# A change to a kernel

A Trainium2 kernel in raw Bass. Each change is traced through the code before it is run; then its result is given, and at the end why.

## The inputs

From the reference program:

~~~python
D_MODEL = 1024
BATCH = 1
SEQ = 256
DEPTH = 2
HEAD_DIM = 64
Q_BLOCK = 128
ROPE_THETA = 10000.0
NORM_EPS = 1e-6
NEG_INF = -1e30
MACARON_WEIGHT = 0.5
FFN_DIM = 2816
MEM_LEN = 256
XA_HEADS = 4
XA_HEAD_DIM = D_MODEL // XA_HEADS
MLA_HEADS = 4
MLA_Q_LORA = 192
MLA_KV_LORA = 128
MLA_NOPE_DIM = 64
MLA_ROPE_DIM = 32
MLA_V_DIM = 64
NSA_HEADS = 4
NSA_CMP_LEN = 32
NSA_CMP_STRIDE = 16
NSA_CMP_HIDDEN = 256
NSA_SEL_LEN = 64
NSA_SEL_BLOCKS = 8
NSA_SEL_Q_BLOCK = 64
NSA_WINDOW = 256
NSA_FORCE_SCORE = 1e4
FOX_HEADS = 4
S5_WIDTH = 256
S5_GROUP = 16
S5_GROUPS = S5_WIDTH // S5_GROUP
S5_STATE = 64
S5_DT_MIN = 1e-3
S5_DT_MAX = 1e-1
N_MIXERS = 4
GROUP_WIDTH = 256
MIX_WIDTH = N_MIXERS * GROUP_WIDTH
MLA_IN = MLA_Q_LORA + MLA_KV_LORA + MLA_ROPE_DIM
NSA_IN = NSA_HEADS * HEAD_DIM + 6 * HEAD_DIM + 3 * NSA_HEADS
FOX_IN = 3 * FOX_HEADS * HEAD_DIM + FOX_HEADS
S5_IN = S5_WIDTH
IN_WIDTH = MLA_IN + NSA_IN + FOX_IN + S5_IN
~~~

The reference program's inputs, by name, type and shape:

~~~text
x: float32 [1, 256, 1024]
mem: float32 [1, 256, 1024]
ffn1_pre_g: float32 [2, 1024]
ffn1_w_gate: float32 [2, 1024, 2816]
ffn1_w_up: float32 [2, 1024, 2816]
ffn1_w_down: float32 [2, 2816, 1024]
ffn1_post_g: float32 [2, 1024]
mix_pre_g: float32 [2, 1024]
mix_w_in: float32 [2, 1024, 2032]
mla_q_norm_g: float32 [2, 192]
mla_w_uq: float32 [2, 192, 384]
mla_kv_norm_g: float32 [2, 128]
mla_w_ukv: float32 [2, 128, 512]
nsa_cmp_pos: float32 [2, 2, 32, 64]
nsa_phi_w1: float32 [2, 2, 2048, 256]
nsa_phi_b1: float32 [2, 2, 256]
nsa_phi_w2: float32 [2, 2, 256, 64]
nsa_gate_b: float32 [2, 12]
fox_f_b: float32 [2, 4]
s5_lambda_re: float32 [2, 16, 64]
s5_lambda_im: float32 [2, 16, 64]
s5_log_dt: float32 [2, 16]
s5_b_re: float32 [2, 16, 64, 16]
s5_b_im: float32 [2, 16, 64, 16]
s5_c_re: float32 [2, 16, 16, 64]
s5_c_im: float32 [2, 16, 16, 64]
s5_d: float32 [2, 16, 16]
s5_glu_w: float32 [2, 256, 256]
s5_glu_b: float32 [2, 256]
mix_group_g: float32 [2, 4, 256]
mix_w_out: float32 [2, 1024, 1024]
mix_post_g: float32 [2, 1024]
xa_pre_g: float32 [2, 1024]
xa_mem_g: float32 [2, 1024]
xa_w_q: float32 [2, 1024, 1024]
xa_w_kv: float32 [2, 1024, 2048]
xa_w_o: float32 [2, 1024, 1024]
xa_post_g: float32 [2, 1024]
ffn2_pre_g: float32 [2, 1024]
ffn2_w_gate: float32 [2, 1024, 2816]
ffn2_w_up: float32 [2, 1024, 2816]
ffn2_w_down: float32 [2, 2816, 1024]
ffn2_post_g: float32 [2, 1024]
~~~

## The kernel

This version passes the check below. Parts that the changes do not touch are left out, as marked.

~~~python
from contextlib import ExitStack
import numpy as np
import concourse.bass as bass
from concourse import mybir
F32 = mybir.dt.float32
F32R = mybir.dt.float32r
ALU = mybir.AluOpType
ACT = mybir.ActivationFunctionType
AX = mybir.AxisListType
DEPTH, S, D, F = 2, 256, 1024, 2816
P = 128
TT = S // P
KT = D // P
UC = 256
UNIT = KT * UC
FU = F // UC
H, HD = 4, 64
MLA_D, MLA_R, MLA_Q, MLA_KV = 96, 32, 192, 128
QK_T = 96
CMP_LEN, CMP_STRIDE = 32, 16
NC_CMP = (S - CMP_LEN) // CMP_STRIDE + 1
CMP_KT = CMP_LEN * HD // P
# ... lines 23 to 25 left out
CH = 4
NCH = S // CH
# ... lines 28 to 35 left out
N_IN = len(IN_UNITS)
IN_W = [sum(b - a for a, b in u) for u in IN_UNITS]
M_PHI = N_IN + 1
KV_UNITS = [N_IN, *range(M_PHI + 4, M_PHI + 11)]
KV_BANK = [1, 1, 3, 1, 0, 1, 0, 1]
M_OUT = M_PHI + 11
M_Q = M_OUT + 4
M_O = M_Q + 4
N_MID = M_O + 4
# ... lines 45 to 58 stand in the diff
    global _at
    _at += n
    return _at - n
C_FFN1, C_MIX, C_XA, C_MEM, C_FFN2, C_GRP = (_cols(KT) for _ in range(6))
C_GLUB, C_PHIB, C_QN, C_KVN = _cols(2), _cols(4), _cols(2), _cols(1)
C_LR, C_LI, C_LDT = (_cols(PAIRS) for _ in range(3))
C_POS, C_GB, C_FB = _cols(2 * CMP_KT), _cols(3 * H), _cols(H)
NCOL = _at
_at = 0
W_UQ, W_UKV, W_GLU, W_PHI2 = _cols(2 * H * MLA_D), _cols(H * 128), _cols(2 * 256), _cols(4 * HD)
W_BR, W_BI, W_CR, W_CI, W_D = (_cols(PAIRS * C2) for _ in range(5))
NMAT = _at
_at = 0
# ... lines 72 to 78 stand in the diff
    p, c = np.arange(P)[:, None], np.arange(P)[None, :]
    k[:, K_ID:K_ID + P] = p == c
    k[:, K_ONE:K_ONE + P] = 1.0
    k[:, K_TRI:K_TRI + P] = p <= c
    k[:, K_MASK:K_MASK + P] = np.where(c <= p, 0.0, NEG)
    end = np.arange(NC_CMP) * CMP_STRIDE + CMP_LEN - 1
# ... lines 85 to 88 left out
    seen = np.arange(S)[:, None] >= end[None, :]
    tokens(K_CNEG, np.where(seen, 0.0, NEG))
    tokens(K_C01, seen.astype(np.float32))
    for cc, ss, dim in ((K_NCC, K_NSS, HD), (K_MCC, K_MSS, MLA_R)):
        inv = np.float32(1.0) / (np.float32(10000.0) ** (np.arange(0, dim, 2, dtype=np.float32) / np.float32(dim)))
        ang = np.arange(S, dtype=np.float32)[:, None] * inv[None, :].astype(np.float32)
        tokens(cc, np.tile(np.cos(ang), (1, 2)))
# ... lines 96 to 101 stand in the diff
    return k
def program(nc, x, memory, weights, cols, mats, post, consts, out, mem_scratch):
    ctx = ExitStack()
    with ctx:
        def sb(name, n, dt=F32):
            return ctx.enter_context(nc.sbuf_tensor(name, [P, n], dt))
        raw = [sb(f"raw{s}", UNIT) for s in range(SLOTS)]
        w_hi = [sb(f"w_hi{s}", UNIT, F32R) for s in range(SLOTS)]
        w_lo = [sb(f"w_lo{s}", UNIT, F32R) for s in range(SLOTS)]
        x_hi = sb("x_hi", KT * S, F32R)
        x_lo = sb("x_lo", KT * S, F32R)
        hid_hi = sb("hid_hi", 2 * S, F32R)
        hid_lo = sb("hid_lo", 2 * S, F32R)
# ... lines 115 to 119 left out
        con = sb("con", NCONST)
# ... lines 121 to 134 left out
        def bank(b, n=1):
            return PS[:, b * 512:(b + n) * 512]
        def v3(ap_, how_, **kw):
            return ap_.rearrange(how_, **kw)
        ident = con[:, K_ID:K_ID + P]
        ones = con[:, K_ONE:K_ONE + P]
        tri = con[:, K_TRI:K_TRI + P]
        mask = con[:, K_MASK:K_MASK + P]
# ... lines 143 to 145 left out
        xh3 = v3(x_hi[:, :], "p (k s) -> p k s", k=KT)
        xl3 = v3(x_lo[:, :], "p (k s) -> p k s", k=KT)
# ... lines 148 to 160 left out
        bl = v3(zone[:, 7696:8176], "p (j k n) -> p j k n", j=2, k=CMP_KT)
# ... lines 162 to 164 left out
        s_w = [v3(qk_a[:, i * 1024:(i + 1) * 1024], "p (g j c) -> p g j c", g=PAIRS, j=CH) for i in range(2)]
        s_lb = v3(zone[:, 0:2048], "p (i g n) -> p i g n", i=2, g=PAIRS)
        s_b4 = [v3(zone[:, i * 1024:(i + 1) * 1024], "p (g n) -> p g n", g=PAIRS) for i in range(2)]
        s_t0 = v3(zone[:, 2048:3072], "p (g r c) -> p g r c", g=PAIRS, r=CH)
        s_cs = [v3(zone[:, 3072 + i * 512:3584 + i * 512], "p (g q) -> p g q", g=PAIRS) for i in range(2)]
        s_c = [v3(zone[:, 4096 + i * 1280:5376 + i * 1280], "p (g j c) -> p g j c", g=PAIRS, j=CH + 1)
# ... lines 171 to 175 left out
        xk = v3(zone[:, 0:2048], "p (k s) -> p k s", k=KT)
# ... lines 177 to 179 left out
        xq = v3(proj[:, 0:2048], "p (k s) -> p k s", k=KT)
# ... lines 181 to 185 left out
        rows_of_t = v3(PS[:, 4 * 512:], "p (k s) -> p k s", k=KT)
# ... lines 187 to 192 left out
        dt_, lrdt, th, kk8, tt8, r4 = (sm(8) for _ in range(6))
        magj, csj, snj, arj, aij, narj, naij, laj = (sm(40) for _ in range(8))
        krd, kid, t8a, t8b, den, rden = (sm(8) for _ in range(6))
# ... lines 196 to 211 left out
        ss_y = [stat(2 * TT) for _ in range(4)]
        ss_eps = [stat(TT) for _ in range(4)]
        def grp(a, lo, hi, every=1):
            return v3(a[N_GRP], "p (t q) -> p t q", t=TT)[:, :, lo:hi:every]
        mx, nb, rc, cumt = (stat(8) for _ in range(4))
        s5_r = stat(TT)
        f_a, f_b2 = v3(stat(8), "p (t h) -> p t h", t=TT), v3(stat(8), "p (t h) -> p t h", t=TT)
# ... lines 219 to 224 stand in the diff
            sem[name], growth[name] = ctx.enter_context(nc.semaphore(name)), per_layer
            return name
        def bc(ap, dim, n):
# ... lines 228 to 235 stand in the diff
                y_part=12, y_sq=16, h_sq=8, mla_sq=1, grp_sq=2, var_done=3, rstd_done=19, xt_ready=32, row_scale=3, row_scale_kept=3,
                x_hi_done=52, x_split=52, h_done=16,
                scaled=2 * FU, tanh_done=2 * FU, gated=2 * FU, gate_out=2 * FU, hid_done=2 * FU, hid_hi_done=2 * FU, hid_split=2 * FU,
                dt_done=1, expo_ready=1, ang_ready=1, trig_done=1, s5_c_done=1, s5_w_done=1,
                proj_done=N_IN, s5_us=1, s5_u_dve=1, s5_t=1, s5_lb_act=1, s5_lb_dve=1, s5_k=1, s5_kd=1,
# ... lines 241 to 247 stand in the diff
                fox_one=1, fox_x=1, fox_e=1, fox_ln=1, fox_lf=1, fox_cum=1, fox_nc=1, fox_ct=1,
                fox_tq=1, fox_tk=1, fox_qt=1, fox_kt=1,
                att_s=4, att_max=4, att_exp=4, att_t=4, att_tc_act=4, att_tc_dve=4, att_pv=4, att_out=4,
                grp_xn=2, grp_t=3, xkv_done=8, xq_done=4, xs=4, xmax=4, xexp=4, xp=4, xt=4, xtc=4, xo=4, xoc=4,
        ).items():
            signal(name, n)
        CREDIT = {"hid_done": 1, "gated": 1, **{n: 1 for n in unit_done + split_done}, "h_done": 4}
# ... lines 255 to 269 left out
            def at(self, name, n):
                return sem[name], self.l * growth[name] + n + CREDIT.get(name, 0)
# ... lines 272 to 275 left out
                if self.name == "pool":
                    self.e.sem_inc(pool_held)
            def end(self):
                assert self.name not in own_steps or self.k == own_steps[self.name], (self.name, self.k)
# ... lines 280 to 288 stand in the diff
        FI_F1, FI_MIX, FI_MEM, FI_MO, FI_XA, FI_XO, FI_F2 = range(7)
        MO_ORDER = [6, 7, 0, 1, 4, 5, 2, 3]
        PRE = [(N_PF1, FI_F1, C_FFN1), (N_PM, FI_MIX, C_MIX), (N_PX, FI_XA, C_XA), (N_PF2, FI_F2, C_FFN2)]
# ... lines 292 to 296 left out
        Y_DONE = [(unit_done[s_], n_ + 1) for s_, n_, _ in (ffn_base(0)[3], mid(M_OUT + 3), mid(M_O + 3), ffn_base(1)[3])]
# ... lines 298 to 311 left out
        x_f = v3(x_hi[:, :].bitcast(F32), "p (k s) -> p k s", k=KT)
        hid_f = hid_hi[:, :].bitcast(F32)
        w_f = [w[:, :].bitcast(F32) for w in w_hi]
        block = ctx.enter_context(nc.Block())
        @block.sync
        def _(sp):
            sp.dma_start(h3[:, 0], x[0:P, :]).then_inc(x_in[0], 16)
            sp.dma_start(con[:, :], consts).then_inc(s_con, 16)
            sp.dma_start(h3[:, 1], x[P:2 * P, :]).then_inc(x_in[1], 16)
            sp.dma_start(pcol[:, :], cols[0]).then_inc(s_first, 16)
            for l in range(DEPTH):
                E = Engine(sp, "sp", l)
                def load(s, unit):
                    sp.dma_start(raw[s][:, :], weights[l * N_UNITS + unit]).then_inc(sem[raw_in[s]], 16)
                def ffn_loads(f):
                    base = f * (3 * FU + N_MID)
                    (g_, _, g0), (u_, _, u0), (d_, _, d0), (z_, _, z0) = ffn_base(f)
                    sp.wait_ge(*E.at(split_done[g_], g0))
                    load(g_, base)
                    sp.wait_ge(*E.at(split_done[u_], u0))
                    load(u_, base + 1)
                    if l == 0 and f == 0:
                        sp.dma_start(mem3, memory.rearrange("(t p) d -> p t d", p=P)).then_inc(s_mem, 16)
                        sp.dma_start(pmat[:, :], mats[0]).then_inc(s_pmat, 16)
                    with sp.Fori(1, FU) as i:
                        sp.wait_ge(*E.at(split_done[g_], g0 + i))
                        load(g_, base + i * 3 - 1)
                        sp.wait_ge(*E.at(split_done[u_], u0 + i))
                        load(u_, base + i * 3)
                        sp.wait_ge(*E.at(split_done[d_], d0 - 1 + i))
                        load(d_, base + i * 3 + 1)
                    sp.wait_ge(*E.at(split_done[z_], z0))
                    load(z_, base + 3 * FU - 1)
# ... lines 345 to 354 stand in the diff
                for q in range(2):
                    sp.wait_ge(sem["h_done"], DEPTH * growth["h_done"] + CREDIT["h_done"] - 4 + 2 * t + q + 1)
                    sp.dma_start(out[t * P:(t + 1) * P, q * 512:(q + 1) * 512],
                                 h3[:, t, q * 512:(q + 1) * 512]).then_inc(out_stored, 16)
            sp.wait_ge(out_stored, 32 * TT)
        @block.gpsimd
        def _(pool):
# ... lines 362 to 368 left out
            half = con[:, K_HALF:K_HALF + 1]
            minus1 = con[:, K_HALF + 1:K_HALF + 2]
            for l in range(DEPTH):
                E = Engine(pool, "pool", l)
                def row_rstd(p):
                    n = PRE[p][0]
                    for t in range(TT):
# ... lines 376 to 379 left out
                        g.tensor_tensor(rstd[n][:, c_], ss[n][:, c_], half, ALU.pow).then_inc(sem["rstd_done"], 1)
                def y_rstd(q):
                    n = POST[q]
                    for t in range(TT):
# ... lines 384 to 387 left out
                        g.tensor_tensor(rstd[n][:, c_], ss_eps[q][:, c_], half, ALU.pow).then_inc(sem["rstd_done"], 1)
                def norm_rstd(k, ss_, rstd_):
                    pool.wait_ge(*E.at("var_done", k + 1))
                    pool.sem_inc(pool_held)
                    h_ = half if len(ss_.shape) == 2 else half.unsqueeze(2)
                    g.tensor_tensor(rstd_, ss_, h_.to_broadcast(list(ss_.shape)), ALU.pow).then_inc(sem["rstd_done"], 1)
                def tt(o, a, b, op):
                    E.step(g.tensor_tensor(o, a, b, op))
                def ts(o, a, s1, op0, s2=None, op1=ALU.bypass):
                    E.step(g.tensor_scalar(o, a, s1, s2, op0, op1))
                def reduce_angle(a, k, t):
                    ts(k, a, 0.15915494309189535, ALU.mult)
                    ts(k, k, 12582912.0, ALU.add)
                    ts(k, k, 12582912.0, ALU.subtract)
                    for part in (6.28125, 1.9350051879882812e-3, 3.0199159819567e-7):
                        ts(t, k, part, ALU.mult)
                        tt(a, a, t, ALU.subtract)
                row_rstd(0)
                if l == 0:
                    pool.wait_ge(b_var, 1)
                    g.tensor_tensor(rstd[N_QM], ss[N_QM], half.to_broadcast([P, 2]), ALU.pow).then_inc(b_rstd, 1)
# ... lines 409 to 414 left out
                powers = con[:, K_MJ:K_MJ + CH + 1]
                def gj(a, w=CH + 1):
                    return v3(a, "p (g j) -> p g j", j=w)
                g.tensor_tensor(gj(laj), bc(lrdt, 2, CH + 1), bc(powers, 1, PAIRS), ALU.mult).then_inc(sem["expo_ready"], 1)
# ... lines 419 to 497 left out
                pool.tensor_copy(vn[:, 1, :, 0:HD], pr3[:, :, I_VW:I_VW + HD]).then_inc(sem["nsa_v"], 1)
                pool.wait_ge(*E.at("nsa_v", 1))
# ... lines 500 to 507 left out
                g.tensor_tensor(s5_r, s5_r, half.to_broadcast([P, TT]), ALU.pow).then_inc(sem["s5_rstd"], 1)
# ... lines 509 to 517 left out
        def _(act):
            a = nc.scalar
            act.wait_ge(s_con, 16)
            for l in range(DEPTH):
                E, N = Engine(act, "act", l), Engine(act, "act", l + 1)
                def split(s, n, ns, w=UC):
                    act.wait_ge(*E.at(unit_done[s], n))
                    act.wait_ge(*E.at(raw_in[s], n * 16 + 16))
                    o, i = (v3(x_[:, :], "p (k n) -> p k n", n=UC)[:, :, 0:w] for x_ in (w_hi[s], raw[s]))
                    a.activation(o, i, ACT.Copy).then_inc(sem[hi_done[s]], 1)
                def next_split(s):
                    act.wait_ge(*N.at(unit_done[s], 0))
                    act.wait_ge(*N.at(raw_in[s], 16))
                    a.activation(w_hi[s][:, :], raw[s][:, :], ACT.Copy).then_inc(sem[hi_done[s]], 1)
                def split_mid(m):
                    s, n, ns = mid(m)
                    split(s, n, ns, IN_W[m] if m < N_IN else UC)
# ... lines 535 to 553 left out
                def fill_hi(p):
                    n, fi, gc = PRE[p]
                    for k in range(KT):
                        act.wait_ge(*E.at("xt_ready", 8 * p + k + 1))
                        a.activation(xh3[:, k], row_tile(p, k), ACT.Copy, scale=pcol[:, gc + k:gc + k + 1]).then_inc(sem["x_hi_done"], 1)
                def ffn_piece(f, i, last):
                    (g_, g, gs), (u_, u, us), (d_, d, ds), _ = ffn_base(f)
                    if not isinstance(i, int) or i > 0:
                        split(d_, d - 1 + i, ds - 1 + i)
                        act.wait_ge(*E.at(unit_done[d_], d - 1 + i))
                        act.wait_ge(*E.at("hid_done", f * FU + i))
                        a.activation(hid_hi[:, :], f_hid, ACT.Copy).then_inc(sem["hid_hi_done"], 1)
# ... lines 566 to 571 left out
                def ffn_tail(f):
                    _, (u_, u, _), _, (z_, z, zs) = ffn_base(f)
                    split(z_, z, zs)
                    act.wait_ge(*E.at(unit_done[u_], u + FU))
                    act.wait_ge(*E.at("hid_done", f * FU + FU))
                    a.activation(x_hi[:, 0:2 * S], f_hid, ACT.Copy).then_inc(sem["hid_hi_done"], 1)
# ... lines 578 to 597 left out
                if l == 0:
                    act.wait_ge(b_t, 1)
                    a.activation(zone[:, 0:2048], PS[:, 0:4 * 512], ACT.Copy).then_inc(b_tc, 1)
# ... lines 601 to 626 left out
                def evac(m):
                    s, n, _ = mid(m)
                    act.wait_ge(*E.at(unit_done[s], n + 1))
# ... lines 630 to 664 left out
                a.activation(zone[:, 0:1024], bank(4, 2),
                                 ACT.Copy).then_inc(sem["s5_lb_act"], 1)
# ... lines 667 to 678 left out
                a.activation(ckv_t, bank(7)[:, 0:S], ACT.Copy, scale=pcol[:, C_KVN:C_KVN + 1]).then_inc(sem["mla_t1c"], 1)
# ... lines 680 to 686 left out
                a.activation(vm[:, :, :, 0:HD], kvp[:, :, :, HD:2 * HD], ACT.Copy).then_inc(sem["mla_nope"], 1)
# ... lines 688 to 693 left out
                a.activation(s_tmp[0], bank(4), ACT.Copy).then_inc(sem["s5_yc"], 1)
                act.wait_ge(*E.at("mla_t2", 1))
                a.activation(qk_a[0:MLA_D, 0:H * S], bank(2, 2)[0:MLA_D], ACT.Copy).then_inc(sem["mla_qt"], 1)
# ... lines 697 to 707 left out
                def attention_t(g):
                    act.wait_ge(*E.at("att_t", POS[g] + 1))
                    a.activation(probs_t[:, 0:512], bank(5), ACT.Copy).then_inc(sem["att_tc_act"], 1)
                def evac_kv(m):
                    s, n, _ = mid(m)
                    q = KV_UNITS.index(m)
                    act.wait_ge(*E.at(unit_done[s], n + 1))
                    if q == 4:
                        act.wait_ge(*E.at("x_split", FILL[FI_MEM] + KT))
                    if q < 4:
                        i = a.activation(zone[:, q * 512:(q + 1) * 512], bank(KV_BANK[q]), ACT.Copy)
                    else:
                        i = a.activation(xv[:, :, (q - 4) * UC:(q - 3) * UC],
                                         v3(bank(KV_BANK[q]), "p (t n) -> p t n", t=TT), ACT.Copy)
# ... lines 722 to 728 left out
                y_to = v3(work[:, 0:512], "p (i q r) -> p i q r", i=2, r=CH)
                for r in range(2):
                    for q in range(4):
                        i = a.activation(y_to[32 * q:32 * q + 32, :, :, r], g_from[32 * r:32 * r + 32, q],
                                         ACT.Copy, scale=0.5)
# ... lines 734 to 741 left out
                for k in range(KT):
                    a.activation(xh3[:, k], zone[:, 2048 + k * S:2048 + (k + 1) * S], ACT.Copy,
                                     scale=pcol[:, C_MEM + k:C_MEM + k + 1]).then_inc(sem["x_hi_done"], 1)
                act.wait_ge(*E.at("nsa_t", 1))
                a.activation(kc2[0:HD, :], bank(6)[0:HD], ACT.Copy).then_inc(sem["nsa_kc"], 1)
                a.activation(nsa_q[0:HD, :], bank(2, 2)[0:HD], ACT.Copy).then_inc(sem["nsa_tc_act"], 1)
                act.wait_ge(*E.at("s5_z", 1))
                for i_ in range(2):
                    i = a.activation(s_tmp[1][:, i_ * S:(i_ + 1) * S], bank(5)[:, i_ * S:(i_ + 1) * S], ACT.Tanh,
                                     scale=0.5, bias=half_b[:, i_:i_ + 1])
# ... lines 752 to 766 stand in the diff
                split_mid(16)
                evac_kv(14)
                attention_t(3)
                act.wait_ge(*E.at("phi_x", 1))
                a.activation(v3(hx2, "p (a n) -> p a n", n=NC_CMP), v3(hx2, "p (a n) -> p a n", n=NC_CMP),
# ... lines 772 to 775 left out
                a.activation(kct[0:HD, 0:NC_CMP], bank(5)[0:HD, 0:NC_CMP], ACT.Copy, scale=0.5)
                a.activation(vct[0:NC_CMP], bank(5)[0:NC_CMP, 64:128], ACT.Copy, scale=0.5).then_inc(sem["phi_c"], 1)
# ... lines 778 to 788 left out
                a.activation(probs_t[0:NC_CMP, 0:1024], bank(6, 2)[0:NC_CMP], ACT.Copy).then_inc(sem["cmp_tc"], 1)
# ... lines 790 to 805 left out
                def mixer_hi(ks):
                    for k in ks:
                        a.activation(xh3[:, k], rows_of_t[:, k], ACT.Copy, scale=pcol[:, C_GRP + k:C_GRP + k + 1]).then_inc(sem["x_hi_done"], 1)
                act.wait_ge(*E.at("s5_out", 1))
                for k in (6, 7):
                    a.activation(xh3[:, k], s_out[:, k - 6], ACT.Copy).then_inc(sem["x_hi_done"], 1)
# ... lines 812 to 830 left out
                def xa_out(q):
                    act.wait_ge(*E.at("xo", q + 1))
                    a.activation(work[:, q * 512:(q + 1) * 512], bank(q % 2), ACT.Copy).then_inc(sem["xoc"], 1)
                for q in range(4):
                    m = M_Q + q
                    split_mid(m + 2)
                    s, n, _ = mid(m)
                    act.wait_ge(*E.at(unit_done[s], n + 1))
                    a.activation(proj[:, q * 512:(q + 1) * 512], bank(4 + q % 2), ACT.Copy).then_inc(sem["xq_done"], 1)
# ... lines 840 to 843 left out
                def xa_hi(q):
                    act.wait_ge(*E.at("xoc", q + 1))
                    a.activation(x_hi[:, q * 512:(q + 1) * 512], work[:, q * 512:(q + 1) * 512], ACT.Copy).then_inc(sem["x_hi_done"], 1)
# ... lines 847 to 861 left out
                act.wait_ge(*E.at("x_split", FILL[FI_F2] + KT))
# ... lines 863 to 878 left out
        def _(dve):
            v = nc.vector
            for l in range(DEPTH):
                E, N = Engine(dve, "dve", l), Engine(dve, "dve", l + 1)
                def tt(o, x_, y_, op):
                    return v.tensor_tensor(o, x_, y_, op)
                def stt(o, x_, s_, y_, op0, op1):
                    return v.scalar_tensor_tensor(out=o, in0=x_, scalar=s_, in1=y_, op0=op0, op1=op1)
                def split(s, ns, w=UC):
                    dve.wait_ge(*E.at(hi_done[s], ns + 1))
                    o, i, j = (v3(x_, "p (k n) -> p k n", n=UC)[:, :, 0:w] for x_ in (w_lo[s][:, :], raw[s][:, :], w_f[s]))
                    tt(o, i, j, ALU.subtract).then_inc(sem[split_done[s]], 1)
                def next_split(s):
                    dve.wait_ge(*N.at(hi_done[s], 1))
                    tt(w_lo[s][:, :], raw[s][:, :], w_f[s], ALU.subtract).then_inc(sem[split_done[s]], 1)
                def split_mid(m):
                    s, n, ns = mid(m)
                    split(s, ns, IN_W[m] if m < N_IN else UC)
# ... lines 897 to 904 left out
                def fill_lo(p):
                    n, fi, gc = PRE[p]
                    for k in range(KT):
                        dve.wait_ge(*E.at("x_hi_done", FILL[fi] + k + 1))
                        stt(xl3[:, k], row_tile(p, k), pcol[:, gc + k:gc + k + 1], x_f[:, k],
                                ALU.mult, ALU.subtract).then_inc(sem["x_split"], 1)
# ... lines 911 to 925 left out
                def ffn_piece(f, i, last):
                    (g_, g, gs), (u_, u, us), (d_, d, ds), (z_, _, zs) = ffn_base(f)
                    if not isinstance(i, int) or i > 0:
                        split(d_, ds - 1 + i)
                        dve.wait_ge(*E.at("hid_hi_done", f * FU + i))
                        tt(hid_lo[:, :], f_hid, hid_f, ALU.subtract).then_inc(sem["hid_split"], 1)
                    if not last:
                        split(g_, gs + 1 + i)
                    dve.wait_ge(*E.at(unit_done[g_], g + 1 + i))
# ... lines 935 to 946 left out
                    dve.wait_ge(*E.at(unit_done[u_], u + 1 + i))
# ... lines 948 to 952 left out
                def ffn_tail(f):
                    dve.wait_ge(*E.at("hid_hi_done", f * FU + FU))
                    tt(x_lo[:, 0:2 * S], f_hid, x_hi[:, 0:2 * S].bitcast(F32), ALU.subtract).then_inc(sem["hid_split"], 1)
# ... lines 956 to 977 left out
                s, n, _ = mid(0)
                dve.wait_ge(*E.at(unit_done[s], n + 1))
# ... lines 980 to 1027 left out
                tt(s_x[1][:, :, 1:NCH + 1], tgq[0], tgq[2], ALU.add).then_inc(sem["s5_x"], 1)
# ... lines 1029 to 1050 left out
                for x_, n_ in ((v3(pr3[:, :, I_NQ:I_KC], "p t (h d) -> p t h d", d=HD), H),
# ... lines 1052 to 1060 left out
                    else:
                        i.then_inc(sem["nsa_rope"], 1)
# ... lines 1063 to 1079 left out
                y_to = v3(work[:, 0:512], "p (i q r) -> p i q r", i=2, r=CH)
# ... lines 1081 to 1085 left out
                def attention_max(g):
# ... lines 1087 to 1093 left out
                    else:
                        E.step(stt(mx, mx, SCALE[g], cumt, ALU.mult, ALU.add))
                        i = tt(nb, cumt, mx, ALU.subtract)
# ... lines 1097 to 1121 left out
                tt(lf[:, :, 0:P:32], flog, f_a, ALU.subtract).then_inc(sem["fox_lf"], 1)
                split_mid(9)
                for k in range(KT):
                    dve.wait_ge(*E.at("x_hi_done", FILL[FI_MEM] + k + 1))
                    stt(xl3[:, k], zone[:, 2048 + k * S:2048 + (k + 1) * S], pcol[:, C_MEM + k:C_MEM + k + 1],
                            x_f[:, k], ALU.mult, ALU.subtract).then_inc(sem["x_split"], 1)
                dve.wait_ge(*E.at("nsa_t", 1))
                v.tensor_copy(nsa_k[0:HD, :], bank(7)[0:HD])
                dve.wait_ge(*E.at("nsa_kc", 1))
                i = v.tensor_copy(kc[HD:P, :, 0:S - 1], v3(bank(6), "p (j s) -> p j s", j=2)[0:HD, :, 1:S])
                i.then_inc(sem["nsa_tc_dve"], 1)
                dve.wait_ge(*E.at("nsa_tc_dve", 1))
                for j in range(2):
                    t16 = kc[:, j].rearrange("p (n r) -> p r n", r=CMP_STRIDE)
                    for half in range(2):
                        ks = slice(half * 8, half * 8 + 8)
# ... lines 1138 to 1143 stand in the diff
                E.step(v.tensor_scalar(s_tmp[3], s_tmp[2], 0.5, None, ALU.mult))
                tt(s_tmp[2], s_tmp[3], s_tmp[3], ALU.mult).then_inc(sem["s5_sq"], 1)
# ... lines 1146 to 1156 stand in the diff
                for k in range(2):
# ... lines 1158 to 1170 stand in the diff
                E.step(tt(hx3, v3(bank(0)[:, 0:64], "p (a n) -> p a n", n=16)[:, :, 0:NC_CMP],
                          bc(pcol[:, C_PHIB:C_PHIB + 4], 2, NC_CMP), ALU.add))
                E.step(tt(hx2, hx, hx, ALU.mult))
                E.step(v.tensor_scalar(hx2, hx2, GELU_A, 1.0, ALU.mult, ALU.add))
# ... lines 1175 to 1183 left out
                c01, cng = (v3(con[:, c_:c_ + TT * NC_CMP], "p (t n) -> p t n", t=TT) for c_ in (K_C01, K_CNEG))
                for t in range(TT):
                    i = stt(cp[:, t * H:(t + 1) * H], c_ps[:, t * H:(t + 1) * H, 0:NC_CMP], HD ** -0.5,
# ... lines 1187 to 1189 left out
                tt(cp, cp, bc(cq8, 2, NC_CMP), ALU.subtract).then_inc(sem["cmp_x"], 1)
# ... lines 1191 to 1200 left out
                tt(cp, cp, bc(cs8, 2, NC_CMP), ALU.mult).then_inc(sem["cmp_p"], 1)
# ... lines 1202 to 1214 left out
                def mixer_lo(n_):
                    dve.wait_ge(*E.at("x_hi_done", FILL[FI_MO] + 2 * n_ + 2))
                    for k in MO_ORDER[2 * n_:2 * n_ + 2]:
                        if k >= 6:
                            i = tt(xl3[:, k], s_out[:, k - 6], x_f[:, k], ALU.subtract)
                        else:
                            i = stt(xl3[:, k], rows_of_t[:, k], pcol[:, C_GRP + k:C_GRP + k + 1], x_f[:, k],
                                    ALU.mult, ALU.subtract)
# ... lines 1223 to 1262 left out
                for q in range(4):
                    dve.wait_ge(*E.at("x_hi_done", FILL[FI_XO] + q + 1))
                    tt(x_lo[:, q * 512:(q + 1) * 512], work[:, q * 512:(q + 1) * 512],
                           x_hi[:, q * 512:(q + 1) * 512].bitcast(F32), ALU.subtract).then_inc(sem["x_split"], 1)
# ... lines 1267 to 1286 left out
        def _(pe):
# ... lines 1288 to 1290 left out
            for l in range(DEPTH):
                E = Engine(pe, "pe", l)
                def mm(o, a_, b_, first, last):
                    return t_.matmul(o, a_, b_, start=first, stop=last)
# ... lines 1295 to 1301 left out
                def unit_feature(s, n, ns, o, fill=None):
                    pe.wait_ge(*E.at(split_done[s], ns + 1))
# ... lines 1304 to 1310 left out
                    i.then_inc(sem[unit_done[s]], 1)
                def unit_tokens(s, n, ns, o, w, fill=None):
                    pe.wait_ge(*E.at(split_done[s], ns + 1))
                    if fill is not None:
                        pe.wait_ge(*E.at("x_split", FILL[fill] + KT))
# ... lines 1316 to 1319 left out
                    i.then_inc(sem[unit_done[s]], 1)
                def unit_rows(s, ns, tiles, first, last, between=None):
                    pe.wait_ge(*E.at(split_done[s], ns + 1))
                    for t in range(TT):
# ... lines 1324 to 1326 left out
                        def tile(j, qs):
                            ah, al = (x_[:, t * P:(t + 1) * P] for x_ in tiles[j])
                            wh, wl = ([w[s][:, j * D + q * 512:j * D + (q + 1) * 512] for q in range(2)]
                                      for w in (w_hi, w_lo))
                            for q in qs:
                                mm(o[q], ah, wh[q], first and j == 0, False)
                                mm(o[q], ah, wl[q], False, False)
                            for q in qs:
                                i = mm(o[q], al, wh[q], False, last and j == 1)
                            return i
# ... lines 1337 to 1345 left out
                    i.then_inc(sem[unit_done[s]], 1)
# ... lines 1347 to 1351 left out
                    def tile(t, k):
                        return t_.transpose(row_tile(p, k)[:, t * P:(t + 1) * P], h3[:, t, k * P:(k + 1) * P], ident)
# ... lines 1354 to 1387 left out
                def ffn_down(f, i, first, last):
                    d_, _, ds = ffn_base(f)[2]
# ... lines 1390 to 1418 left out
                def token_unit(m, fill=None):
                    s, n, ns = mid(m)
# ... lines 1421 to 1423 left out
                s, n, ns = mid(0)
# ... lines 1425 to 1471 left out
                for g in range(PAIRS):
                    o = bank(4)[:, g * NCH:(g + 1) * NCH]
                    for q in range(2):
                        mm(o, s_c[q][:, g, 1:CH + 1], s_x[q][:, g, 0:NCH], q == 0, False)
                    i = mm(o, s_t0[:, g], s_u[:, g], False, True)
# ... lines 1477 to 1482 left out
                for src, b0 in ((q_tok, 2), (k_tok, 6)):
                    for hh in range(H):
                        for t in range(TT):
                            i = t_.transpose(v3(bank(b0, 2), "p (h s) -> p h s", h=H)[0:MLA_D, hh, t * P:(t + 1) * P],
                                             src[:, t, hh], ident)
                i.then_inc(sem["mla_t2"], 1)
                token_unit(7)
                def scores(g):
                    for hh in range(H):
                        for o, w, at in ((s1[:, hh], S, P), (s0[:, hh], P, 0)):
                            i = mm(o, head_q(g, hh)[:, at:at + P], head_k(g, hh)[:, 0:w], True, True)
                    i.then_inc(sem["att_s"], 1)
                def probs_transposed(g):
                    pe.wait_ge(s_con, 16)
                    pe.wait_ge(*E.at("att_exp", POS[g] + 1))
                    for hh in range(H):
                        for b, at in ((5, hh * S), (6, hh * S + P), (7, 1024 + hh * P)):
                            i = t_.transpose(bank(b)[:, hh * P:(hh + 1) * P], probs[:, at:at + P], ident)
                    i.then_inc(sem["att_t"], 1)
                def times_values(g):
                    pe.wait_ge(*E.at("att_tc_act", POS[g] + 1))
                    pe.wait_ge(*E.at("att_tc_dve", POS[g] + 1))
                    for hh in range(H):
                        mm(o_ps[0][:, hh], probs_t[:, 1024 + hh * P:1024 + (hh + 1) * P], head_v(g, 0, hh), True, True)
                        for t in range(TT):
                            i = mm(o_ps[1][:, hh], probs_t[:, t * 512 + hh * P:t * 512 + (hh + 1) * P],
# ... lines 1509 to 1516 left out
                for q in range(2):
                    for k in range(2):
                        i = mm(bank(5)[:, q * S:(q + 1) * S], pmat[:, W_GLU + k * 256 + q * P:W_GLU + k * 256 + (q + 1) * P],
# ... lines 1520 to 1523 left out
                pe.wait_ge(*E.at("nsa_rope", 1))
                pe.wait_ge(s_con, 16)
                pe.wait_ge(*E.at("fox_e", 1))
                for hh in range(H):
                    for t in range(TT):
                        t_.transpose(v3(bank(2, 2), "p (h s) -> p h s", h=H)[0:HD, hh, t * P:(t + 1) * P],
                                     pr3[:, t, I_NQ + hh * HD:I_NQ + (hh + 1) * HD], ident)
                for q, (b, at) in enumerate(((6, I_KC), (6, I_VC), (7, I_KSL), (7, I_KW))):
                    for t in range(TT):
                        i = t_.transpose(bank(b)[0:HD, (q % 2) * S + t * P:(q % 2) * S + (t + 1) * P],
                                         pr3[:, t, at:at + HD], ident)
                i.then_inc(sem["nsa_t"], 1)
# ... lines 1536 to 1545 stand in the diff
                    q = KV_UNITS.index(m)
                    if q == 0:
                        pe.wait_ge(*E.at("proj_done", 8))
                    elif q == 1:
# ... lines 1550 to 1554 left out
                    if q < 4:
                        unit_feature(s, n, ns, bank(KV_BANK[q]), FI_MEM if q == 0 else None)
                    else:
                        unit_tokens(s, n, ns, bank(KV_BANK[q]), UC)
                kv_unit(9)
                pe.wait_ge(s_con, 16)
                pe.wait_ge(*E.at("s5_zt", 1))
                pe.wait_ge(s_con, 16)
                pe.wait_ge(*E.at("nsa_tc_act", 1))
# ... lines 1564 to 1570 stand in the diff
                pe.wait_ge(*E.at("fox_lf", 1))
                mm(bank(5)[:, 0:P], lf[:, 0], tri, True, True)
                mm(bank(5)[:, P:S], lf[:, 0], ones, True, False)
                mm(bank(5)[:, P:S], lf[:, 1], tri, False, True)
                mm(bank(5)[:, 256:260], tri, lf[:, 0, 0:P:32], True, True)
                mm(bank(5)[:, 260:264], ones, lf[:, 0, 0:P:32], True, False)
                i = mm(bank(5)[:, 260:264], tri, lf[:, 1, 0:P:32], False, True)
# ... lines 1578 to 1580 left out
                for t in range(TT):
                    for k in range(2):
                        i = mm(bank(1)[:, S + t:S + t + 1], s_tmp[2][:, k * S + t * P:k * S + (t + 1) * P], ones[:, 0:1],
# ... lines 1584 to 1586 left out
                def fox_heads(at, b, name):
                    for hh in range(H):
                        for t in range(TT):
                            i = t_.transpose(v3(bank(b, 2), "p (h s) -> p h s", h=H)[0:HD, hh, t * P:(t + 1) * P],
                                             pr3[:, t, at + hh * HD:at + (hh + 1) * HD], ident)
# ... lines 1592 to 1597 left out
                for t in range(TT):
                    i = mm(bank(1)[:, t * P:(t + 1) * P], s5_r[:, t:t + 1].to_broadcast([P, P]), ident, True, True)
# ... lines 1600 to 1603 left out
                pe.wait_ge(*E.at("fox_qt", 1))
                pe.wait_ge(*E.at("fox_kt", 1))
                scores(3)
                phi_unit(13)
# ... lines 1608 to 1615 stand in the diff
                times_values(3)
                pe.wait_ge(*E.at("phi_hid", 1))
                for f in range(2):
                    mm(bank(5)[0:HD, 0:NC_CMP], pmat[:, W_PHI2 + f * HD:W_PHI2 + (f + 1) * HD],
                       hx[:, f * NC_CMP:(f + 1) * NC_CMP], f == 0, f == 1)
                for f in (2, 3):
                    i = mm(bank(5)[0:NC_CMP, 64:128], hx[:, f * NC_CMP:(f + 1) * NC_CMP],
# ... lines 1623 to 1629 left out
                for t in range(TT):
                    for hh in range(H):
                        i = mm(c_ps[:, t * H + hh, 0:NC_CMP], qn[0:HD, hh, t * P:(t + 1) * P], kct[0:HD, 0:NC_CMP],
# ... lines 1633 to 1639 left out
                pe.wait_ge(*E.at("nsa_v", 1))
# ... lines 1641 to 1643 left out
                for hh in range(H):
                    for t in range(TT):
                        i = t_.transpose(v3(bank(6, 2), "p (h s) -> p h s", h=H)[0:NC_CMP, hh, t * P:(t + 1) * P],
                                         cp[:, t * H + hh], ident)
# ... lines 1648 to 1652 left out
                for t in range(TT):
                    for hh in range(H):
                        i = mm(bank(5)[:, (t * H + hh) * HD:(t * H + hh + 1) * HD],
                               probs_t[0:NC_CMP, hh * S + t * P:hh * S + (t + 1) * P], vct[0:NC_CMP], True, True)
# ... lines 1657 to 1662 left out
                def mixer_transposed(ks):
                    for k in ks:
                        for t in range(TT):
                            i = t_.transpose(rows_of_t[:, k, t * P:(t + 1) * P],
                                             mix_out[:, t * 768 + k * P:t * 768 + (k + 1) * P], ident)
# ... lines 1668 to 1676 left out
                for q in range(4):
                    s, n, ns = mid(M_OUT + q)
# ... lines 1679 to 1685 left out
                pe.wait_ge(*E.at("x_split", FILL[FI_MO] + KT))
# ... lines 1687 to 1694 left out
                def xa_transposed(q):
                    pe.wait_ge(s_con, 16)
                    pe.wait_ge(*E.at("xp", q + 1))
                    for t in range(TT):
                        for m_ in range(TT):
                            i = t_.transpose(bank(2 + q % 2)[:, m_ * S + t * P:m_ * S + (t + 1) * P],
                                             probs[:, (q % 2) * 512 + t * S + m_ * P:(q % 2) * 512 + t * S + (m_ + 1) * P],
                                             ident)
                    i.then_inc(sem["xt"], 1)
                def xa_values(q):
# ... lines 1705 to 1707 left out
                    for d in range(2):
                        for m_ in range(TT):
                            i = mm(bank(q % 2)[:, d * S:(d + 1) * S], xv[:, m_, q * UC + d * P:q * UC + (d + 1) * P],
                                   probs_t[:, (q % 2) * 512 + m_ * S:(q % 2) * 512 + (m_ + 1) * S], m_ == 0, m_ == 1)
                    i.then_inc(sem["xo"], 1)
                for q in range(4):
                    s, n, ns = mid(M_Q + q)
                    unit_feature(s, n, ns, bank(4 + q % 2), FI_XA if q == 0 else None)
# ... lines 1716 to 1726 left out
                for q in range(4):
                    s, n, ns = mid(M_O + q)
                    pe.wait_ge(*E.at("x_split", FILL[FI_XO] + q + 1))
                    unit_rows(s, ns, [(xh3[:, 2 * q + k], xl3[:, 2 * q + k]) for k in range(2)], q == 0, q == 3)
# ... lines 1731 to 1733 left out
def pack(inputs):
    g = {k: np.ascontiguousarray(v) for k, v in inputs.items()}
    w = np.zeros((DEPTH * N_UNITS, P, UNIT), np.float32)
    def tall(m):
        u = np.zeros((P, KT, UC), np.float32)
        u[:, :, :m.shape[1]] = m.reshape(KT, P, -1).transpose(1, 0, 2)
        return u.reshape(P, UNIT)
    def wide(m):
        return m.reshape(2, P, D).transpose(1, 0, 2).reshape(P, UNIT)
    for l in range(DEPTH):
        at = l * N_UNITS
        def put(u):
            nonlocal at
            w[at] = u
            at += 1
        def ffn(n):
            gate, up, down = (g[f"ffn{n}_w_{x}"][l] for x in ("gate", "up", "down"))
            c = [slice(i * UC, (i + 1) * UC) for i in range(FU)]
            for i in range(FU + 1):
                if i < FU:
                    put(tall(gate[:, c[i]]))
                    put(tall(up[:, c[i]]))
                if i:
                    put(wide(down[c[i - 1]]))
        ffn(1)
        for ranges in IN_UNITS:
# ... lines 1760 to 1768 stand in the diff
            put(wide(g["mix_w_out"][l][q * UC:(q + 1) * UC]))
        for q in range(4):
            put(tall(g["xa_w_q"][l][:, q * UC:(q + 1) * UC]))
        for q in range(4):
            put(wide(g["xa_w_o"][l][q * UC:(q + 1) * UC]))
        ffn(2)
        assert at == (l + 1) * N_UNITS
    cols = np.zeros((DEPTH + 1, P, NCOL), np.float32)
    mats = np.zeros((DEPTH + 1, P, NMAT), np.float32)
    post = np.zeros((DEPTH * 4, D), np.float32)
    def col(a, n):
        return a.reshape(n, P).T
    for l in range(DEPTH):
        c, m = cols[l], mats[l]
        for base, name in ((C_FFN1, "ffn1_pre_g"), (C_MIX, "mix_pre_g"), (C_XA, "xa_pre_g"),
                           (C_MEM, "xa_mem_g"), (C_FFN2, "ffn2_pre_g"), (C_GRP, "mix_group_g")):
            c[:, base:base + KT] = col(g[name][l], KT)
        c[:, C_GLUB:C_GLUB + 2] = col(g["s5_glu_b"][l], 2)
        c[:, C_PHIB:C_PHIB + 4] = col(g["nsa_phi_b1"][l], 4)
        c[:QK_T, C_QN:C_QN + 2] = g["mla_q_norm_g"][l].reshape(2, QK_T).T
# ... lines 1789 to 1793 left out
        c[:, C_POS:C_POS + 2 * CMP_KT] = col(g["nsa_cmp_pos"][l], 2 * CMP_KT)
        c[:, C_GB:C_GB + 3 * H] = g["nsa_gate_b"][l][None]
        c[:, C_FB:C_FB + H] = g["fox_f_b"][l][None]
        m[:QK_T, W_UQ:W_UQ + 768] = g["mla_w_uq"][l].reshape(2, QK_T, 384).transpose(1, 0, 2).reshape(QK_T, 768)
        m[:, W_UKV:W_UKV + 512] = g["mla_w_ukv"][l]
        m[:, W_GLU:W_GLU + 512] = g["s5_glu_w"][l].reshape(2, P, 256).transpose(1, 0, 2).reshape(P, 512)
        m[:, W_PHI2:W_PHI2 + 256] = g["nsa_phi_w2"][l].reshape(4, P, HD).transpose(1, 0, 2).reshape(P, 256)
        for q in range(G5):
# ... lines 1802 to 1807 left out
            for j in range(CH):
# ... lines 1809 to 1812 left out
    return {"x": g["x"].reshape(S, D), "mem": g["mem"].reshape(S, D), "weights": w, "cols": cols,
            "mats": mats, "post": post, "consts": constants()}
def kernel(**inputs):
# ... lines 1816 to 1821 left out
    mem_scratch = nc.dram_tensor("mem_scratch", (P, KT * S), F32).ap()
    program(nc, *args, out, mem_scratch)
    r = run_bass_kernel_spmd(nc, [arrays], core_ids=[0])
    return r.results[0]["out"].reshape(1, S, D)
~~~

## The check

Each version is built for the chip and then run in the instruction-level simulator with its race detector on. The run must end, and the outputs must be finite and agree with the reference within bounds. A version can fail by a data race, a semaphore race, a deadlock, NaN or inf, wrong values, a read of memory that it has not written, or a refusal by the build. The simulator fills memory that was never written with NaN and refuses most reads of bytes that still belong to an earlier tile.

## Change 1, to the kernel above

~~~diff
--- before.py
+++ after.py
@@ -45,14 +45,12 @@
 SLOTS = 3
 assert N_MID % SLOTS == 0
 MID_N = N_MID // SLOTS
-PHI_M = list(range(M_PHI, M_PHI + 4))
 FFN_SLOTS = ((0, 1, 2, 0), (1, 2, 0, 1))
 def mid_slot(m):
     return (m + 1) % SLOTS
 def ffn_uses(f, s):
     return sum(n * (s == q) for n, q in zip((FU, FU, FU - 1, 1), FFN_SLOTS[f]))
 SLOT_USES = [ffn_uses(0, s) + MID_N + ffn_uses(1, s) for s in range(SLOTS)]
-SPLITS = [SLOT_USES[s] - sum(mid_slot(m) == s for m in PHI_M) for s in range(SLOTS)]
 N_UNITS = 2 * 3 * FU + N_MID
 _at = 0
 def _cols(n):
@@ -72,7 +70,7 @@
 K_ID, K_ONE, K_TRI, K_MASK = (_cols(P) for _ in range(4))
 K_CNEG, K_C01 = _cols(TT * NC_CMP), _cols(TT * NC_CMP)
 K_NCC, K_NSS, K_MCC, K_MSS = _cols(TT * HD), _cols(TT * HD), _cols(TT * MLA_R), _cols(TT * MLA_R)
-K_MJ, K_MQ, K_HALF = _cols(CH + 1), _cols(NCH), _cols(3)
+K_MJ, K_MQ, K_HALF, K_FOLD = _cols(CH + 1), _cols(NCH), _cols(3), _cols(NC_CMP)
 NCONST = _at
 def constants():
     k = np.zeros((P, NCONST), np.float32)
@@ -96,6 +94,7 @@
         tokens(ss, np.tile(np.sin(ang), (1, 2)))
     k[:, K_MJ:K_MJ + CH + 1] = np.arange(CH + 1)
     k[:, K_MQ:K_MQ + NCH] = np.arange(NCH)
+    k[:2 * NC_CMP, K_FOLD:K_FOLD + NC_CMP] = np.tile(np.eye(NC_CMP), (2, 1))
     k[:, K_HALF:K_HALF + 1] = -0.5
     k[:, K_HALF + 1:K_HALF + 2] = -1.0
     k[:, K_HALF + 2:K_HALF + 3] = np.pi / 2
@@ -219,6 +218,7 @@
         kct, vct = rope_t[:, 0:16], rope_t[:, 16:80]
         cp = v3(rope_t[:, 128:128 + 120], "p (a n) -> p a n", n=NC_CMP)
         phi_rows = rope_t[:, 256:768]
+        blocks = [v3(x_[:, 0:2 * NC_CMP * CMP_KT], "p (k n) -> p k n", k=CMP_KT) for x_ in (hid_hi, hid_lo)]
         cq8, cs8 = rope_t[:, 80:88], rope_t[:, 88:96]
         sem, growth = {}, {}
         def signal(name, per_layer):
@@ -228,8 +228,8 @@
             a = ap.unsqueeze(dim)
             return a.to_broadcast([n if i == dim else d for i, d in enumerate(a.shape)])
         raw_in = [signal(f"raw_in{s}", 16 * SLOT_USES[s]) for s in range(SLOTS)]
-        hi_done = [signal(f"hi_done{s}", SPLITS[s]) for s in range(SLOTS)]
-        split_done = [signal(f"split_done{s}", SPLITS[s]) for s in range(SLOTS)]
+        hi_done = [signal(f"hi_done{s}", SLOT_USES[s]) for s in range(SLOTS)]
+        split_done = [signal(f"split_done{s}", SLOT_USES[s]) for s in range(SLOTS)]
         unit_done = [signal(f"unit_done{s}", SLOT_USES[s]) for s in range(SLOTS)]
         for name, n in dict(
                 pcol_in=16, pmat_in=16, gain_in=64, mem_in=16,
@@ -241,7 +241,7 @@
                 s5_t0_act=1, s5_t0_dve=1, s5_v=1, s5_x=1, s5_y=1, s5_yc=1, s5_ga=1, s5_th=1, s5_g=1,
                 s5_sc_act=1, s5_sc_dve=1, s5_z=1, s5_zt=1, s5_sq=1, s5_ss=1, s5_var=1, s5_rstd=1, s5_rstd_all=1, s5_out=1,
                 mla_xn=1, mla_t1=1, mla_t1c=1, mla_qkv=1, mla_nope=1, mla_tok=1, mla_t2=1, mla_qt=1, mla_kt=1,
-                nsa_rope=1, nsa_v=1, nsa_t=1, nsa_kc=1, nsa_tc_act=1, nsa_tc_dve=1, blocks_done=1,
+                nsa_rope=1, nsa_v=1, nsa_t=1, nsa_kc=1, nsa_tc_act=1, nsa_tc_dve=1, blocks_done=2, blocks_hi=1,
                 phi_h=1, phi_t=1, phi_x=1, phi_th=1, phi_hid=1, phi_out=1, phi_c=1,
                 gate_x=1, gate_th=1, gates_done=1,
                 cmp_s=1, cmp_x=1, cmp_e=1, cmp_p=1, cmp_t=1, cmp_tc=1, cmp_o=1, cmp_done=1,
@@ -280,9 +280,9 @@
         def mid(m):
             s = mid_slot(m)
             n = ffn_uses(0, s) + sum(mid_slot(q) == s for q in range(m))
-            return s, n, n - sum(mid_slot(q) == s and q < m for q in PHI_M)
+            return s, n, n
         def ffn_base(f):
-            at = [(s, f * (ffn_uses(0, s) + MID_N), f * (SPLITS[s] - ffn_uses(1, s))) for s in FFN_SLOTS[f]]
+            at = [(s, f * (ffn_uses(0, s) + MID_N), f * (SLOT_USES[s] - ffn_uses(1, s))) for s in FFN_SLOTS[f]]
             (g, n, ns) = at[0]
             return [*at[:3], (g, n + FU, ns + FU)]
         FILL = [0, 8, 16, 24, 32, 40, 44]
@@ -345,10 +345,7 @@
                 ffn_loads(0)
                 for m in range(N_MID):
                     s, n, ns = mid(m)
-                    if m - SLOTS in PHI_M:
-                        sp.wait_ge(*E.at(unit_done[s], n))
-                    else:
-                        sp.wait_ge(*E.at(split_done[s], ns))
+                    sp.wait_ge(*E.at(split_done[s], ns))
                     load(s, 3 * FU + m)
                 ffn_loads(1)
             for t in range(TT):
@@ -752,15 +749,23 @@
                 i.then_inc(sem["s5_zt"], 1)
                 act.wait_ge(*E.at("gate_x", 1))
                 a.activation(gates, gates, ACT.Tanh, scale=0.5).then_inc(sem["gate_th"], 1)
+                act.wait_ge(*E.at("blocks_done", 1))
+                for j in range(2):
+                    i = a.activation(blocks[j][:, :, 0:NC_CMP], bl[:, j], ACT.Copy)
+                i.then_inc(sem["blocks_hi"], 1)
+                split_mid(10)
                 evac_kv(9)
                 attention_t(0)
+                split_mid(11)
                 act.wait_ge(*E.at("fox_cum", 1))
                 for hh in range(H):
                     i = a.activation(ka[HD:HD + 1, hh], bank(5)[32 * hh:32 * hh + 1, 0:S], ACT.Copy,
                                      scale=-1.0 / SCALE[3])
                 i.then_inc(sem["fox_nc"], 1)
+                split_mid(12)
                 act.wait_ge(*E.at("fox_tq", 1))
                 a.activation(qk_a[0:HD, 0:H * S], bank(6, 2)[0:HD], ACT.Copy).then_inc(sem["fox_qt"], 1)
+                split_mid(13)
                 split_mid(14)
                 split_mid(15)
                 attention(3)
@@ -1138,6 +1143,11 @@
                         pos = pcol[:, C_POS + j * CMP_KT + half * 8:C_POS + j * CMP_KT + half * 8 + 8]
                         i = tt(bl[:, j, ks], t16[:, 0:CMP_STRIDE:2, half:half + NC_CMP], bc(pos, 2, NC_CMP), ALU.add)
                 i.then_inc(sem["blocks_done"], 1)
+                dve.wait_ge(*E.at("blocks_hi", 1))
+                for j in range(2):
+                    i = tt(blocks[j][:, :, NC_CMP:2 * NC_CMP], bl[:, j], blocks[j][:, :, 0:NC_CMP].bitcast(F32), ALU.subtract)
+                i.then_inc(sem["blocks_done"], 1)
+                split_mid(10)
                 attention_copy(0)
                 dve.wait_ge(*E.at("s5_zt", 1))
                 E.step(stt(s_tmp[2], s_tmp[1], 1.0, s_tmp[0], ALU.add, ALU.mult))
@@ -1146,11 +1156,13 @@
                 dve.wait_ge(*E.at("gate_th", 1))
                 v.tensor_scalar(gates, gates, 0.5, 0.5, ALU.mult, ALU.add).then_inc(sem["gates_done"], 1)
                 dve.wait_ge(*E.at("gates_done", 1))
+                split_mid(11)
                 attention_out(0)
                 dve.wait_ge(*E.at("fox_nc", 1))
                 v.tensor_copy(cumt, bank(5)[:, 256:264]).then_inc(sem["fox_ct"], 1)
                 dve.wait_ge(*E.at("s5_ss", 1))
                 v.tensor_scalar(s5_r, bank(1)[:, S:S + TT], 1.0 / 256, EPS, ALU.mult, ALU.add).then_inc(sem["s5_var"], 1)
+                split_mid(12)
                 dve.wait_ge(*E.at("fox_tk", 1))
                 v.tensor_copy(qk_a[0:HD, H * S:], bank(2, 2)[0:HD]).then_inc(sem["fox_kt"], 1)
                 dve.wait_ge(*E.at("s5_rstd_all", 1))
@@ -1158,13 +1170,14 @@
                     i = stt(s_out[:, k], s_out[:, k], pcol[:, C_GRP + 6 + k:C_GRP + 7 + k], bank(1)[:, 0:S],
                             ALU.mult, ALU.mult)
                 i.then_inc(sem["s5_out"], 1)
+                split_mid(13)
                 split_mid(14)
                 dve.wait_ge(*E.at("fox_ct", 1))
                 attention_max(3)
                 split_mid(15)
                 s, n, _ = mid(M_PHI + 3)
                 dve.wait_ge(*E.at(unit_done[s], n + 1))
-                v.tensor_copy(phi_rows[0:NC_CMP], bank(0)[0:NC_CMP]).then_inc(sem["phi_h"], 1)
+                v.tensor_copy(phi_rows[0:2 * NC_CMP], bank(0)[0:2 * NC_CMP]).then_inc(sem["phi_h"], 1)
                 split_mid(16)
                 dve.wait_ge(*E.at("phi_t", 1))
                 hx3 = v3(hx, "p (a n) -> p a n", n=NC_CMP)
@@ -1536,10 +1549,18 @@
                 def phi_unit(m):
                     s, n, _ = mid(m)
                     q = m - M_PHI
-                    pe.wait_ge(*E.at(raw_in[s], 16 * (n + 1)))
-                    for k in range(CMP_KT):
-                        i = mm(bank(0)[0:NC_CMP, q * P:(q + 1) * P], bl[:, q // 2, k], raw[s][:, k * P:(k + 1) * P],
-                               k == 0, k == CMP_KT - 1)
+                    j, half = q // 2, q % 2
+                    pe.wait_ge(*E.at(split_done[s], ns + 1))
+                    o = bank(0)[:, j * UC:(j + 1) * UC]
+                    for k in range(KT):
+                        b_ = blocks[j][:, half * KT + k]
+                        wh, wl = (w[s][:, k * UC:(k + 1) * UC] for w in (w_hi, w_lo))
+                        first, last = half == 0 and k == 0, half == 1 and k == KT - 1
+                        if first:
+                            mm(o[0:2 * NC_CMP], b_, wh, True, False)
+                        mm(o[0:NC_CMP], b_[:, 0:NC_CMP], wl, False, False)
+                        if not first:
+                            i = mm(o[0:2 * NC_CMP], b_, wh, False, last)
                     i.then_inc(sem[unit_done[s]], 1)
                 def kv_unit(m):
                     s, n, ns = mid(m)
@@ -1564,7 +1585,7 @@
                 pe.wait_ge(s_con, 16)
                 pe.wait_ge(*E.at("nsa_tc_dve", 1))
                 probs_transposed(0)
-                pe.wait_ge(*E.at("blocks_done", 1))
+                pe.wait_ge(*E.at("blocks_done", 2))
                 pe.wait_ge(*E.at("proj_done", 9))
                 phi_unit(10)
                 times_values(0)
@@ -1608,8 +1629,8 @@
                 kv_unit(14)
                 pe.wait_ge(*E.at("phi_h", 1))
                 for q in range(4):
-                    i = mm(bank(0)[:, q * 16:q * 16 + NC_CMP], phi_rows[0:NC_CMP, q * P:(q + 1) * P],
-                           ident[0:NC_CMP, 0:NC_CMP], True, True)
+                    i = mm(bank(0)[:, q * 16:q * 16 + NC_CMP], phi_rows[0:2 * NC_CMP, q * P:(q + 1) * P],
+                           con[0:2 * NC_CMP, K_FOLD:K_FOLD + NC_CMP], True, True)
                 i.then_inc(sem["phi_t"], 1)
                 probs_transposed(3)
                 kv_unit(15)
@@ -1760,9 +1781,8 @@
             put(tall(np.concatenate([g["mix_w_in"][l][:, a:b] for a, b in ranges], 1)))
         put(tall(g["xa_w_kv"][l][:, 0:UC]))
         for j in range(2):
-            for f in range(2):
-                u = g["nsa_phi_w1"][l, j][:, f * P:(f + 1) * P]
-                put(u.reshape(CMP_KT, P, P).transpose(1, 0, 2).reshape(P, UNIT))
+            for half in range(2):
+                put(tall(g["nsa_phi_w1"][l, j][half * KT * P:(half + 1) * KT * P]))
         for q in range(1, 8):
             put(tall(g["xa_w_kv"][l][:, q * UC:(q + 1) * UC]))
         for q in (3, 0, 2, 1):
~~~

### Trace

**Step 1. The hunks, in order.**
- H1: removes `PHI_M` and `SPLITS`.
- H2, H3: add `K_FOLD`, 15 columns of `con`, with rows 0:30 holding two stacked 15×15 identities.
- H4: `blocks[j]` are [128, 16, 30] views of `hid_hi` (j=0) and `hid_lo` (j=1), both F32R.
- H5: `hi_done` and `split_done` grow by `SLOT_USES[s]`.
- H6: `blocks_done=2`, new `blocks_hi=1`.
- H7: `mid` returns `s, n, n`; `ffn_base` uses `SLOT_USES`.
- H8: SP waits on `split_done[s]` before every mid load.
- H9: ACT copies `bl` into `blocks[j][:, :, 0:15]` and adds `split_mid(10..13)`.
- H10 to H12: DVE writes `blocks[j][:, :, 15:30]`, adds `split_mid(10..13)`, and copies 30 rows of bank 0 into `phi_rows`.
- H13: `phi_unit` is rewritten on `w_hi`/`w_lo`, waits on `split_done[s]` at `ns + 1`, and writes bank 0.
- H14: PE waits for `blocks_done` 2.
- H15: the fold matmul uses `K_FOLD` with 30 contraction rows.
- H16: `pack` lays each phi unit out with `tall`.

**Step 2. Constants.** NC_CMP = (256−32)//16+1 = 15 and CMP_KT = 32·64/128 = 16. `phi_unit(10)` is the first call, so M_PHI = 10 and N_IN = 9. Then M_OUT = 21, M_Q = 25, M_O = 29, N_MID = 33, MID_N = 11. The slots of m = 10, 11, 12, 13 are 2, 0, 1, 2. The view `blocks[j]` takes 480 of the 512 columns of its tensor, so it fits.

**Step 3. Is `ns` bound in `phi_unit`?** The context line is `s, n, _ = mid(m)`, unchanged, and the new line is `pe.wait_ge(*E.at(split_done[s], ns + 1))`. `ns` is not local, so Python takes it from the enclosing `def _(pe)`. That function has `s, n, ns = mid(0)` in its layer loop before the `phi_unit` calls, so the name is bound and the trace raises no error. The later printed assignments (`mid(M_OUT + q)`, `mid(M_Q + q)`, `mid(M_O + q)`) come after the phi calls. The `ns` in `token_unit` and `kv_unit` is local to those functions. Left-out lines 1425 to 1471 could rebind it; the printed binding is `mid(0)`.

**Step 4. What value does the wait get?** ffn_uses(0, s) with FFN_SLOTS[0] = (0,1,2,0) and counts (11,11,10,1) gives 12, 11, 10 for slots 0, 1, 2. `mid(0)` gives s = 1, n = 11, so the captured `ns` is 11 and every phi unit waits for index 12, plus credit 1. The index each unit needs is its own n + 1:
- m=10, slot 2: earlier slot-2 units are 1, 4, 7; n = 13; it needs 14.
- m=11, slot 0: earlier units 2, 5, 8; n = 15; it needs 16.
- m=12, slot 1: earlier units 0, 3, 6, 9; n = 15; it needs 16.
- m=13, slot 2: n = 14; it needs 15.

Index 12 on slot 2 is the split of m=4. On slot 0 it is the last FFN split. On slot 1 it is the split of m=0. PE has already waited past each of these: `token_unit(7)` needed slot 2 at 13 and `kv_unit(9)` needed slot 1 at 15. All four waits pass at once and order nothing. Any value left by an earlier unit m ≤ 9 is at most ns = 14. That falls short for m=11 and m=12, which need ns = 15.

**Step 5. Does another wait cover `phi_unit(10)`?** PE reads `w_hi[2]` and `w_lo[2]` after `blocks_done` 2 and `proj_done` 9. ACT increments `blocks_hi` and only then runs `split_mid(10)`, which writes `w_hi[2]`. DVE increments `blocks_done` to 2 and only then runs `split_mid(10)`, which writes `w_lo[2]`. So `blocks_done` 2 precedes both writes in their queues. `proj_done` counts N_IN = 9 evacuations of units 0 to 8; their call sites are left out, and nothing printed places them after `split_mid(10)`. `probs_transposed(0)` waits on `att_exp` of group 0, whose ACT call site is also left out. DVE's split has no printed link to PE other than `split_done[2]`. The removed wait on `raw_in[s]` is gone too. The write of `w_lo[2]` by DVE and the read by PE's `mm(o[0:NC_CMP], b_[:, 0:NC_CMP], wl, ...)` are therefore unordered. The Trainium skill, "Trainium Architecture — The Big Picture", states that the engines run independently and are ordered only through semaphores. This is a data race on SBUF.

**Step 6. Is the overlap real in time?** ACT's split of m=10 waits on `unit_done[2]` at 13, which is m=7, and on `raw_in[2]` at 16·14. It then starts right after `blocks_hi`. DVE's two subtractions and ACT's 2048-column copy run side by side. PE starts its 16 matmuls as soon as `blocks_done` is 2, while DVE still waits on `hi_done[2]` 14. PE would read m=7's low parts or half-written data. The memory was written earlier, so no unwritten read arises, and the race is met before any output comparison.

**Step 7. Can it deadlock first?** ACT `split_mid(11)` waits on `unit_done[0]` 15 (m=8, done earlier) and on its load, which SP issues after `split_done[0]` 15. ACT `split_mid(12)` needs `kv_unit(9)`, which PE issues before the phi units. ACT `split_mid(13)` needs `unit_done[2]` 14 from `phi_unit(10)`. `split_mid(14)` needs `phi_unit(11)`, whose call site is left out. Since PE's phi waits pass at once, they close no cycle. The SP loads chain on splits that ACT and DVE now perform for every m, which matches the growth `SLOT_USES`. In `ffn_base`, SLOT_USES − ffn_uses(1) equals ffn_uses(0) + MID_N, so `ns` equals `n` there as well.

**Step 8. The `blocks` views.** ACT reads `bl` after `blocks_done` 1. DVE reads the high part after `blocks_hi` 1. PE reads both after `blocks_done` 2. The last PE reads of `hid_hi` in FFN 1 precede, in PE's matmul order, the mixer work that `blocks_done` depends on. The F32R writes have the forms of `a.activation(hid_hi[:, :], f_hid, ...)` and `tt(hid_lo[:, :], ...)`, here on strided views. The stationary operand is float32r with 15 or 30 columns; the Trainium skill does not say whether an odd column count is refused, so a build refusal stays possible but unproven.

**Step 9. PSUM flags in bank 0.** For j=0, the first matmul sets start on partitions 0:30, columns 0:256, and the rest accumulate through q=1. For j=1, q=2 sets start on columns 256:512. The Trainium skill, "PSUM — Partial Sum Buffer", states that this clears the bits of the bank's quadrant and not the data. Group j=0 is complete by then, provided the calls run 10, 11, 12, 13, so its sums survive. The final matmul of each call is `i`, on 30 rows, and carries `unit_done`.

**Step 10. Fold and pack.** `phi_rows[0:30]` times `K_FOLD[0:30]` gives out[c, n] = row n + row 15+n, the high plus low sums. Column block q covers j = q//2 and feature half q%2, as before. `tall` of rows half·1024 onward gives k-tile half·8+k, which matches `blocks[j][:, half * KT + k]`. The four units keep `at` at its asserted count.

**Step 11. Forecast.** The layout, counts and PSUM flags check out. The certain fault is the stale `ns` in `phi_unit`: the wait on `split_done[s]` targets index 12, long since met, so PE reads `w_hi[2]` and `w_lo[2]` in `phi_unit(10)` of layer 0 with no order against the ACT and DVE splits of unit 10. Wrong values would follow, but the race detector should stop the run first. A build refusal of the narrow float32r operand ranks below, as merely possible. The expected failure is a data race.

Verdict before the run: it fails with a data race (chance of passing: 4 in 100).

### Result

The version failed with a data race.

~~~text
RaceCondition: Single-core race (core 0)
READ(w_hi2) without proper synchronization with prior op WRITE(w_hi2) which is Activation instruction #179, but this READ is only synchronized with Activation instructions through #178.
Prior Instruction I-1395 : ACT Activation wait:S[raw_in2]>=224 out=[dt.float32r@w_hi2_set:[[2048, 128], [1, 2048]]] in=[dt.float32@raw2_set:[[2048, 128], [1, 2048]], 0, 1, 0] func=ActivationFunctionType.Copy  update:S[hi_done2]++1
Current Instruction I-4968 :  PE Matmult wait:S[split_done2]>=13 out=[dt.float32@PS_set:[[4096, 30], [1, 256]]] in=[dt.float32r@w_hi2_set:[[2048, 128], [1, 256]], dt.float32r@hid_hi_set:[[512, 128], [1, 30]]] start_tensor_calc=True stop_tensor_calc=False tile_size=(128, 32) tile_position=(0, 0) 
~~~

## Trying a fix

Step 4 already found this fault. The message's `S[split_done2]>=13` is index 12 plus credit 1, from the stale `ns` of `mid(0)`, while unit 10 needs index 14; the unordered write is ACT's split of `w_hi2`. The repair binds `ns` where `phi_unit` unpacks `mid(m)`.

~~~diff
--- before.py
+++ after.py
@@ -1548,5 +1548,5 @@
                 i.then_inc(sem["nsa_t"], 1)
                 def phi_unit(m):
-                    s, n, _ = mid(m)
+                    s, n, ns = mid(m)
                     q = m - M_PHI
                     j, half = q // 2, q % 2
~~~

Each phi unit now waits for its own split, which follows ACT's copy through `hi_done`, so both `w_hi` and `w_lo` are ordered before the reads. The new risk is a deadlock: PE now waits on splits that stand behind other waits in the ACT and DVE queues, and some call sites are left out. The values from the narrow float32r operands, the PSUM accumulation on 15 of 30 rows and the rewriting of `hid_hi` and `hid_lo` after the phi units are also untested so far. Chance of passing: 66 in 100.

The patched version passed the check.

The run confirms that with a local `ns` the waits order the splits before PE's reads and close no deadlock; the patched version was not run on a chip. The patch cures the fault. It gives up no part of the change and adds only the order that the reads need. The one binding serves all four phi units, and the code shows no other place to mend. No run tested the other hunks alone.

## Why change 1 failed

The deciding rule comes from the code: PE may read `w_hi[s]` and `w_lo[s]` only after that unit's own `split_done`. Before the change, PE read `raw[s]` behind a `raw_in[s]` wait on the local `n`. A chip would be harmed too (not run): the Trainium skill, "Trainium Architecture — The Big Picture", has engines ordered only by semaphores, so PE could read unit 7's weights or half-written ones.

The trace in hindsight. Steps 3 and 4 decided it. One sentence of Step 5 is false: `blocks_done` 2 precedes only DVE's write of `w_lo[2]` in its queue, while ACT's write of `w_hi[2]` follows `blocks_hi` and has no order against `blocks_done` 2. The step's conclusion stands. Step 3 rested on left-out lines not rebinding `ns`; the message confirms the value 11 for `phi_unit(10)`. Step 5 rested on the left-out sites of `proj_done` and `att_exp`; the message shows that they do not order PE after ACT's split of unit 10. Step 5 stressed DVE's write of `w_lo[2]`; the reported pair is ACT's write of `w_hi2` and the first matmul's read. Step 7 excluded a cycle because the phi waits passed at once; in the patched version they do not, and its run shows no deadlock. Step 8's doubt about the narrow float32r operand is settled for the build: the patched version keeps it.

To carry over. When a change rewrites a wait inside a nested function, check that each name in its count is bound locally, since an unpacking such as `s, n, _` can leave a name to resolve silently to the enclosing scope. Compute the resulting semaphore value and compare it with the increment of the unit being read.
